# A change to a kernel

A Trainium2 kernel in Tile. Each change is traced through the code before it is run; then its result is given, and at the end why.

## The inputs

From the reference program:

~~~python
D_MODEL = 1024
BATCH = 1
SEQ = 512
DEPTH = 2
N_BRANCH = 4
BRANCH_W = 256
GM_GROUPS = 4
GM_CHUNK = 128
GM_GD = BRANCH_W // GM_GROUPS
POOL_WINDOWS = (2, 4, 8, 16)
POOL_GD = BRANCH_W // len(POOL_WINDOWS)
ATT_HEADS = 4
ATT_HD = BRANCH_W // ATT_HEADS
IDX_HEADS = 4
IDX_HD = 32
TOPK_MAX = 256
Q_BLOCK = 128
REL_BUCKETS = 32
REL_MAX_DIST = 128
CONV_K = 31
D_FF = 2816
EPS = 1e-6
IN_SIZES = (2 * BRANCH_W, BRANCH_W, BRANCH_W, BRANCH_W, BRANCH_W, IDX_HEADS * IDX_HD, IDX_HD, IDX_HEADS, 2 * BRANCH_W, N_BRANCH * D_MODEL)
IN_COLS = 2 * BRANCH_W + 4 * BRANCH_W + IDX_HEADS * IDX_HD + IDX_HD + IDX_HEADS + 2 * BRANCH_W + N_BRANCH * D_MODEL
kernel_name = 'hybrid_gated_parallel_mixers'
_drawn_inputs = setup_inputs
def setup_inputs(seed: int = 0) -> dict:
    key = jax.random.key(seed)
    ks = jax.random.split(key, 24)
    f32 = jnp.float32
    def nrm(k, shape, scale):
        return jax.random.normal(k, shape, f32) * scale
    def gain(k, shape):
        return 1.0 + 0.05 * jax.random.normal(k, shape, f32)
    L, D, C, F = DEPTH, D_MODEL, BRANCH_W, D_FF
    return {
        'x': nrm(ks[0], (BATCH, SEQ, D), 1.0),
        'ffn1_pre_g': gain(ks[1], (L, D)),
        'ffn1_post_g': gain(ks[2], (L, D)),
        'ffn1_w_gu': nrm(ks[3], (L, D, 2 * F), D ** -0.5),
        'ffn1_w_down': nrm(ks[4], (L, F, D), F ** -0.5),
        'mix_pre_g': gain(ks[5], (L, D)),
        'mix_post_g': gain(ks[6], (L, D)),
        'w_in': nrm(ks[7], (L, D, IN_COLS), D ** -0.5),
        'gm_v_g': gain(ks[8], (L, C)),
        'gm_ws': nrm(ks[9], (L, GM_GROUPS, GM_CHUNK, GM_CHUNK), GM_CHUNK ** -0.5),
        'gm_b': 1.0 + 0.1 * jax.random.normal(ks[10], (L, GM_GROUPS, GM_CHUNK), f32),
        'pool_w': nrm(ks[11], (L, len(POOL_WINDOWS), POOL_GD, POOL_GD), POOL_GD ** -0.5),
        'pool_scale': gain(ks[12], (L, C)),
        'conv_dw': nrm(ks[13], (L, CONV_K, C), CONV_K ** -0.5),
        'conv_b': nrm(ks[14], (L, C), 0.02),
        'conv_ln_g': gain(ks[15], (L, C)),
        'conv_ln_b': nrm(ks[16], (L, C), 0.02),
        'w_branch': nrm(ks[17], (L, N_BRANCH, C, D), C ** -0.5),
        'w_out': nrm(ks[18], (L, D, D), D ** -0.5),
        'ffn2_pre_g': gain(ks[19], (L, D)),
        'ffn2_post_g': gain(ks[20], (L, D)),
        'ffn2_w_gu': nrm(ks[21], (L, D, 2 * F), D ** -0.5),
        'ffn2_w_down': nrm(ks[22], (L, F, D), F ** -0.5),
        'rel_bias': nrm(ks[23], (REL_BUCKETS, ATT_HEADS), 0.5),
    }
def setup_inputs(seed=0):
    import zlib
    import numpy as np
    out = dict(_drawn_inputs(seed))
    spreads = {}
    factors = {'gm_v_g': 3.476, 'conv_b': 3.157, 'conv_ln_b': 5.698}
    for name, (base, spread) in spreads.items():
        noise = np.random.default_rng([zlib.crc32(name.encode()), seed]).standard_normal(out[name].shape)
        drawn = base * np.exp(spread * noise) if base else spread * noise
        out[name] = __import__('jax').numpy.asarray(drawn.astype(out[name].dtype))
    for name, factor in factors.items():
        out[name] = (out[name] * factor).astype(out[name].dtype)
    return out
~~~

## The kernel

This version passes the check below. Parts that the changes do not touch are left out, as marked.

~~~python
import math
from contextlib import ExitStack
import numpy as np
import concourse.bass as bass
import concourse.tile as tile
from concourse import mybir
from concourse.masks import make_identity
from concourse._compat import with_exitstack
F32 = mybir.dt.float32
F32R = mybir.dt.float32r
I32 = mybir.dt.int32
AF = mybir.ActivationFunctionType
ALU = mybir.AluOpType
AX = mybir.AxisListType
P = 128
N = 512
D = 1024
KD = D // P
DEPTH = 2
F = 2816
NF = F // P
GROUPS = ((0, 8), (8, 15), (15, 22))
C = 256
EPS = 1e-6
BUCKETS = 32
CONV_K = 31
TOPK = 128
NEG = -1e30
FILL = -3e38
GONE = -3.4e38
HALVES = ((0, 256), (256, 512))
FULL = (0, 512)
TAIL = 4
ACTIVE = 3
V_F1PRE, V_F1POST, V_MPRE, V_MPOST, V_F2PRE, V_F2POST = 0, 8, 16, 24, 32, 40
V_PS, V_CB, V_LG, V_LB, V_DW = 48, 50, 52, 54, 56
NV = 118
T_KI, T_QI, T_Q, T_K, T_V, T_P, T_CZ, T_UV, T_G = 0, 1, 2, 4, 6, 8, 10, 14, 18
NT = 50
class Builder:
    def __init__(self, ctx, tc, a):
        self.tc, self.nc, self.a = tc, tc.nc, a
        self.sb = ctx.enter_context(tc.tile_pool(name="sb", bufs=1))
        self.ps = ctx.enter_context(tc.tile_pool(name="ps", bufs=1, space=bass.MemoryType.PSUM))
        self.n = 0
        self.c6 = -1
        self.bg = []
        self.turn = self.tick = 0
        self.wake = {}
        self.consts()
        self.consts2()
    def t(self, shape, dt, tag, bufs):
        self.n += 1
        return self.sb.tile(shape, dt, name=f"{tag}_{self.n}", tag=tag, bufs=bufs)
    def tmp(self, dt=F32, w=N):
        return self.t([P, w], dt, "t", 12)
    def ring(self, dt=F32R):
        return self.t([P, N], dt, "h", 20)
    def pt(self, tag="mm", shape=(P, N)):
        self.n += 1
        return self.ps.tile(list(shape), F32, name=f"{tag}_{self.n}", tag=tag, bufs={"mm": 4, "at": 2, "st": 2}[tag])
    def cyc(self):
        self.c6 = (self.c6 + 1) % 3
        return self.pt("at" if self.c6 == 0 else "mm")
    def consts(self):
        nc, sb, a = self.nc, self.sb, self.a
        self.xt = [sb.tile([P, N], F32, name=f"x{k}") for k in range(KD)]
        self.vec = sb.tile([P, DEPTH * NV], F32, name="vec")
        nc.sync.dma_start(self.vec, a["vec"])
    def first(self, sub):
        nc = self.nc
        ws = sub.head_weights()
        ws[0]()
        nc.sync.dma_start(self.xt[0], self.a["x"][:, 0, :])
        ws[1]()
        for k in range(1, KD):
            nc.sync.dma_start(self.xt[k], self.a["x"][:, k, :])
        self.split_x(sub.pre, FULL)
        ws[2]()
        ws[3]()
        sub.head(FULL)
        self.pre_sq(FULL)
        self.pre_stats()
    def consts2(self):
        nc, sb = self.nc, self.sb
        self.ident = sb.tile([P, P], F32, name="ident")
        make_identity(nc, self.ident)
        self.ones = sb.tile([P, P], F32, name="ones")
        nc.vector.memset(self.ones, 1.0)
    def late_consts(self):
        nc, sb, a = self.nc, self.sb, self.a
        cm = self.cmask = sb.tile([P, P], F32, name="cmask")
        nc.gpsimd.memset(cm, 0.0)
        nc.gpsimd.affine_select(out=cm, in_=cm, pattern=[[-1, P]], compare_op=ALU.is_ge, fill=FILL,
                                base=0, channel_multiplier=1)
        self.inv = sb.tile([P, 2, 16], F32, name="inv")
        nc.sync.dma_start(self.inv, a["inv"])
        rb = sb.tile([BUCKETS, 4], F32, name="rb")
        nc.sync.dma_start(rb, a["rel_bias"])
        self.rb31 = sb.tile([P, 4], F32, name="rb31")
# ... lines 101 to 110 left out
    def late_consts2(self):
        nc, sb, dr = self.nc, self.sb, self.a["rlin"]
# ... lines 113 to 118 left out
        self.tb = sb.tile([P, 4, 256], F32, name="tb")
# ... lines 120 to 123 left out
    def v(self, l, off, n=1):
        return self.vec[:, l * NV + off:l * NV + off + n]
    def pump(self, ns):
        self.tick += 1
        while ns > 0:
            ready = [g for g in self.bg[:ACTIVE] if self.wake.get(g, 0) <= self.tick]
            if not ready:
                return
            g = ready[self.turn % len(ready)]
            self.turn += 1
            try:
                v = next(g)
                if isinstance(v, tuple):
                    v, k = v
                    self.wake[g] = self.tick + k
                ns -= max(v, 1)
            except StopIteration:
                self.bg.remove(g)
    def finish(self, gs):
        while any(g in self.bg for g in gs):
            self.pump(1000)
    def weights(self, src, n, pool=False):
        nc = self.nc
        raw = self.t([P, 1024], F32, "raw", 2)
        nc.sync.dma_start(raw[:, :n], src)
        h = self.t([P, 1024], F32R, "wH", 4)
        lo = self.t([P, 1024], F32R, "wL", 4)
        nc.scalar.activation(h[:, :n], raw[:, :n], AF.Copy)
        e = nc.gpsimd if pool else nc.vector
        e.tensor_tensor(lo[:, :n], raw[:, :n], h.bitcast(F32)[:, :n], op=ALU.subtract)
        return h, lo
    def split(self, src, h=None, lo=None, cs=FULL, scale=None):
        nc = self.nc
        h = h if h is not None else self.ring()
        lo = lo if lo is not None else self.ring()
        s = slice(*cs)
        if scale is None:
            nc.scalar.activation(h[:, s], src[:, s], AF.Copy)
            nc.vector.tensor_tensor(lo[:, s], src[:, s], h.bitcast(F32)[:, s], op=ALU.subtract)
        else:
            nc.scalar.activation(h[:, s], src[:, s], AF.Copy, scale=scale)
            nc.vector.scalar_tensor_tensor(lo[:, s], src[:, s], scale, h.bitcast(F32)[:, s],
                                           op0=ALU.mult, op1=ALU.subtract)
        return h, lo
    def mm3(self, out, pairs, first=True, last=True):
        self.mm3s([(out, pairs)], first, last)
    def mm3s(self, jobs, first=True, last=True):
        n = len(jobs[0][1])
        order = []
        for ks in (range(n - 1), range(n - 1, n)):
            order += [(k, o) for k in ks for o in ((0, 0), (1, 0))]
            order += [(k, (0, 1)) for k in ks]
        for i, (k, (a, b)) in enumerate(order):
            for out, pairs in jobs:
                w, m = pairs[k]
                self.nc.tensor.matmul(out, w[a], m[b], start=(first and i == 0), stop=(last and i == 3 * n - 1))
    def pairs(self, w, mv, cs):
        s = slice(*cs)
        wh, wl = w
        return [((wh[:, k * P:(k + 1) * P], wl[:, k * P:(k + 1) * P]), (mh[:, s], ml[:, s]))
                for k, (mh, ml) in enumerate(mv)]
    def gemm(self, out, w, mv, cs=FULL):
        self.mm3(out[:, slice(*cs)], self.pairs(w, mv, cs))
    def gemm2(self, outs, ws, mv, cs=FULL):
        for i in range(0, len(outs), 2):
            self.mm3s([(o[:, slice(*cs)], self.pairs(w, mv, cs)) for o, w in zip(outs[i:i + 2], ws[i:i + 2])])
    def rsqrt(self, y, v):
        nc = self.nc
        w = v.shape[-1]
        t = self.t([P, 8], F32, "s8", 8)[:, :w]
        nc.vector.tensor_scalar(t.bitcast(I32), v.bitcast(I32), 1, None, op0=ALU.logical_shift_right)
        nc.vector.tensor_scalar(y.bitcast(I32), t.bitcast(I32), -1.0, float(0x5f3759df), op0=ALU.mult, op1=ALU.add)
        for _ in range(3):
            nc.vector.tensor_tensor(t, y, y, op=ALU.mult)
            nc.vector.scalar_tensor_tensor(t, t, -0.5, v, op0=ALU.mult, op1=ALU.mult)
            nc.vector.scalar_tensor_tensor(y, t, 1.5, y, op0=ALU.add, op1=ALU.mult)
    def s8(self, w):
        return self.t([P, 8], F32, "s8", 8)[:, :w]
    def compact(self, tiles, cs):
        c0, c1 = cs[0] // P, cs[1] // P
        ps = self.pt("st")
        for c in range(c0, c1):
            for i, s in enumerate(tiles):
                self.nc.tensor.matmul(ps[:, c - c0:c - c0 + 1], s[:, c * P:(c + 1) * P], self.ones[:, 0:1],
                                      start=(i == 0), stop=(i == len(tiles) - 1))
        return ps[:, :c1 - c0]
    def diag(self, r, cs):
        c0, c1 = cs[0] // P, cs[1] // P
        dg = self.tmp()
        for c in range(c0, c1):
            self.nc.vector.tensor_scalar(dg[:, c * P:(c + 1) * P], self.ident, r[:, c - c0:c - c0 + 1], None,
                                         op0=ALU.mult)
        return dg
    def spread(self, dg, cs):
        ps = self.pt("st")
        s = slice(*cs)
        self.nc.tensor.matmul(ps[:, s], self.ones, dg[:, s], start=True, stop=True)
        return ps
    def split_x(self, g, cs):
        if cs[0] == 0:
            self.xh = [self.t([P, N], F32R, "xH", 8) for _ in range(KD)]
            self.xl = [self.t([P, N], F32R, "xL", 8) for _ in range(KD)]
        for k in range(KD):
            self.split(self.xt[k], self.xh[k], self.xl[k], cs, scale=self.v(g[0], g[1] + k))
    @property
    def xm(self):
        return list(zip(self.xh, self.xl))
    def pre_sq(self, cs):
        if cs[0] == 0:
            self.sqx = self.tmp()
        for k in range(KD):
            self.sq_add(self.sqx, self.xt[k], cs, k == 0, cs == HALVES[0])
    def pre_stats(self):
        nc = self.nc
        self.rc = self.t([P, 4], F32, "rc", 2)
        self.rb_ = self.t([P, N], F32, "rb_", 1)
        ps = self.compact([self.sqx], FULL)
        ms = self.s8(4)
        nc.vector.tensor_scalar(ms, ps, 1.0 / D, EPS, op0=ALU.mult, op1=ALU.add)
        self.rsqrt(self.rc, ms)
        pb = self.spread(self.diag(self.rc, FULL), FULL)
        nc.scalar.activation(self.rb_, pb, AF.Copy)
    def post_stats(self, sq, cs, half):
        nc = self.nc
        c0 = cs[0] // P
        ps = self.compact([sq], cs)
        w = ps.shape[-1]
        ms, r = self.s8(w), self.s8(w)
        if half:
            rc = self.rc_prev[:, c0:c0 + w]
            t = self.s8(w)
            nc.vector.tensor_tensor(t, rc, rc, op=ALU.mult)
            nc.vector.scalar_tensor_tensor(ms, ps, 1.0 / D, t, op0=ALU.mult, op1=ALU.mult)
            nc.vector.tensor_scalar(ms, ms, EPS, None, op0=ALU.add)
            self.rsqrt(r, ms)
            nc.vector.scalar_tensor_tensor(r, r, 0.5, rc, op0=ALU.mult, op1=ALU.mult)
        else:
            nc.vector.tensor_scalar(ms, ps, 1.0 / D, EPS, op0=ALU.mult, op1=ALU.add)
            self.rsqrt(r, ms)
        return self.spread(self.diag(r, cs), cs)
    def post(self, hs, pb, g, cs, nxt):
        nc = self.nc
        s = slice(*cs)
        for k in range(KD):
            u = self.tmp()
            nc.vector.scalar_tensor_tensor(u[:, s], hs[k][:, s], self.v(g[0], g[1] + k), pb[:, s],
                                           op0=ALU.mult, op1=ALU.mult)
            e = nc.gpsimd if k % 2 else nc.vector
            e.tensor_tensor(self.xt[k][:, s], self.xt[k][:, s], u[:, s], op=ALU.add)
            if nxt is None:
                nc.sync.dma_start(self.a["out"][:, k, s], self.xt[k][:, s])
    def sq_add(self, acc, src, cs, first, pool=False):
        nc = self.nc
        s = slice(*cs)
        if first:
            nc.scalar.activation(acc[:, s], src[:, s], AF.Square)
        else:
            q = self.tmp()
            nc.scalar.activation(q[:, s], src[:, s], AF.Square)
            e = nc.gpsimd if pool else nc.vector
            e.tensor_tensor(acc[:, s], acc[:, s], q[:, s], op=ALU.add)
class FFN:
    half = True
    def __init__(self, b, l, name, pre, post):
        self.b, self.l, self.pre, self.post = b, l, (l, pre), (l, post)
        self.wgu, self.wdn = b.a[name + "_w_gu"], b.a[name + "_w_down"]
    def gu_weights(self, f, pool=False):
        return [self.b.weights(self.wgu[self.l, f, ab], 1024, pool) for ab in range(2)]
    def gu_evac(self, pa, pb):
        b, nc = self.b, self.b.nc
        a1 = b.tmp()
        nc.vector.tensor_tensor(a1, pa, b.rb_, op=ALU.mult)
        nc.scalar.activation(a1, a1, AF.Silu)
        hp = b.tmp()
        nc.vector.tensor_tensor(hp, pb, a1, op=ALU.mult)
        return b.split(hp)
    def head_weights(self):
        self.hw = []
        return [lambda f=f, ab=ab: self.hw.append(self.b.weights(self.wgu[self.l, f, ab], 1024))
                for f in range(2) for ab in range(2)]
    def head(self, cs):
        b = self.b
        if cs[0] == 0:
            if self is not b.subs[0]:
                self.hw = [w for f in range(2) for w in self.gu_weights(f, True)]
            hp = [b.pt() for _ in range(4)]
            self.hp = [hp[:2], hp[2:]]
        b.gemm2(self.hp[0] + self.hp[1], self.hw, b.xm, cs)
    def dn_weights(self, d, f0, f1):
        return self.b.weights(self.wdn[self.l, d, :, f0:f1, :].rearrange("p f c -> p (f c)"), (f1 - f0) * P)
    def rest(self):
        b, nc = self.b, self.b.nc
        b.rc_prev = b.rc
        self.o = [None] * KD
        for gi, (f0, f1) in enumerate(GROUPS):
            if gi and self is b.subs[0]:
                b.late_consts() if gi == 1 else b.late_consts2()
            nxt = b.subs[min(b.subs.index(self) + 1, len(b.subs) - 1)]
            if gi == 1 and isinstance(nxt, Mix):
                nxt.params()
            hm = []
            for f in range(f0, f1):
                if f < 2:
                    pa, pb = self.hp[f]
                else:
                    wa, wb = self.gu_weights(f)
                    pa, pb = b.cyc(), b.cyc()
                    b.gemm(pa, wa, b.xm)
                    b.gemm(pb, wb, b.xm)
                hm.append(self.gu_evac(pa, pb))
            self.hm, self.g = hm, (f0, f1)
            last = gi == len(GROUPS) - 1
            if last:
                self.sq = b.tmp()
            for d in range(KD - TAIL if last else KD):
                w = self.dn_weights(d, f0, f1)
                p = b.cyc()
                b.gemm(p, w, hm)
                if gi == 0:
                    self.o[d] = b.t([P, N], F32, "y", 8)
                    nc.scalar.activation(self.o[d], p, AF.Copy)
                else:
                    nc.vector.tensor_tensor(self.o[d], p, self.o[d], op=ALU.add)
                if last:
                    b.sq_add(self.sq, self.o[d], FULL, d == 0)
    def tail(self, cs):
        b, nc = self.b, self.b.nc
        s = slice(*cs)
        ds = range(KD - TAIL, KD)
        if cs[0] == 0:
            self.tw = [self.dn_weights(d, *self.g) for d in ds]
            self.tp = [b.pt() for d in ds]
        for i, d in enumerate(ds):
            b.gemm(self.tp[i], self.tw[i], self.hm, cs)
            nc.vector.tensor_tensor(self.o[d][:, s], self.tp[i][:, s], self.o[d][:, s], op=ALU.add)
            b.sq_add(self.sq, self.o[d], cs, False)
    def hs(self):
        return self.o
class Mix:
    half = False
    def __init__(self, b, l):
        self.b, self.l, self.pre, self.post = b, l, (l, V_MPRE), (l, V_MPOST)
    def w(self, i, pool=False):
        return self.b.weights(self.b.a["w_in"][self.l, i], 1024, pool)
    def head(self, cs):
        b = self.b
        if cs[0] == 0:
            self.hw = [self.w(i, True) for i in range(4)]
            self.hp = [b.pt() for i in range(4)]
        b.gemm2(self.hp, self.hw, b.xm, cs)
    def params(self):
        b, nc, l, a = self.b, self.b.nc, self.l, self.b.a
        raw = b.t([P, 1024], F32, "raw", 2)
        nc.sync.dma_start(raw[:, :512], a["gm_ws"][l])
        nc.gpsimd.affine_select(out=raw[:, :512], in_=raw[:, :512], pattern=[[0, 4], [1, P]],
                                compare_op=ALU.is_ge, fill=0.0, base=0, channel_multiplier=-1)
        self.wsh = b.t([P, 512], F32R, "wsh", 1)
        self.wsl = b.t([P, 512], F32R, "wsl", 1)
        b.split(raw, self.wsh, self.wsl)
        self.gmb = b.t([P, 2, P], F32, "gmb", 1)
        g = a["gm_b"]
        for j in range(2):
            nc.sync.dma_start(self.gmb[64 * j:64 * j + 64],
                              bass.AP(tensor=g.tensor, offset=g.offset + (l * 4 + j) * P,
                                      ap=[[0, 64], [2 * P, 2], [1, P]]))
        self.vg = b.t([P, C], F32, "vg", 1)
        g = a["gm_v_g"]
        nc.sync.dma_start(self.vg, bass.AP(tensor=g.tensor, offset=g.offset + l * C, ap=[[0, P], [1, C]]))
        raw = b.t([P, 1024], F32, "raw", 2)
        nc.sync.dma_start(raw[:, :256], a["pool_w"][l])
        self.pwh = b.t([P, 256], F32R, "pwh", 1)
        self.pwl = b.t([P, 256], F32R, "pwl", 1)
        b.split(raw, self.pwh, self.pwl, (0, 256))
        self.ln2 = b.t([P, 4], F32, "ln2", 1)
        nc.vector.tensor_scalar(self.ln2, b.v(l, V_LG, 4), 0.5, None, op0=ALU.mult)
    def col(self, i, pool=False):
        b = self.b
        if i < 4:
            return self.hp[i]
        w = self.w(i, i >= T_P)
        p = b.pt("at" if i in (4, 5) else "mm")
        b.gemm(p, w, b.xm)
        return p
    def norm(self, i, out=None, scale=None):
        b, nc = self.b, self.b.nc
        p = self.col(i)
        if i >= T_P:
            b.pump(3000)
        z = b.tmp() if out is None else out
        if scale is None:
            nc.vector.tensor_tensor(z, p, b.rb_, op=ALU.mult)
        else:
            nc.vector.scalar_tensor_tensor(z, p, scale, b.rb_, op0=ALU.mult, op1=ALU.mult)
        return z
    def rest(self):
# ... lines 419 to 473 left out
        self.ym = []
        b.finish(pool)
        self.gates(1, self.b1, 5000)
        b.finish(gmlp)
# ... lines 478 to 481 left out
        self.gates(2, self.b2, 5000)
        self.o = [None] * KD
        self.sq = b.tmp()
        for d0 in range(0, KD - TAIL, 2):
            ds = range(d0, d0 + 2)
            w = [b.weights(b.a["w_out"][l, d], 1024, True) for d in ds]
            p = [b.cyc() for d in ds]
            b.gemm2(p, w, self.ym)
            for i, d in enumerate(ds):
                self.o[d] = b.t([P, N], F32, "y", 8)
                nc.scalar.activation(self.o[d], p[i], AF.Copy)
                b.sq_add(self.sq, self.o[d], FULL, d == 0)
    def tail(self, cs):
        b, nc = self.b, self.b.nc
        s = slice(*cs)
        ds = range(KD - TAIL, KD)
        if cs[0] == 0:
            self.tw = [b.weights(b.a["w_out"][self.l, d], 1024) for d in ds]
            self.tp = [b.pt() for d in ds]
            for d in ds:
                self.o[d] = b.t([P, N], F32, "y", 8)
        for i, d in enumerate(ds):
            b.gemm(self.tp[i], self.tw[i], self.ym, cs)
            nc.scalar.activation(self.o[d][:, s], self.tp[i][:, s], AF.Copy)
            b.sq_add(self.sq, self.o[d], cs, False)
    def hs(self):
        return self.o
    def gates(self, n, br, ns):
        b, nc, l = self.b, self.b.nc, self.l
        for d in range(KD):
            if d % 4 == 0:
                w = b.weights(b.a["w_branch"][l, n, d // 4], 1024)
            pz = self.col(T_G + n * KD + d)
            th = b.tmp()
            nc.vector.tensor_tensor(th, pz, b.rb_, op=ALU.mult)
            nc.scalar.activation(th, th, AF.Tanh, scale=0.5)
            pp = b.pt()
            c = (d % 4) * P
            b.mm3(pp, [((w[0][:, k * 512 + c:k * 512 + c + P], w[1][:, k * 512 + c:k * 512 + c + P]), br[k])
                       for k in range(2)])
            if self.y[d] is None:
                self.y[d] = b.t([P, N], F32, "y", 8)
                nc.vector.scalar_tensor_tensor(self.y[d], th, 1.0, pp, op0=ALU.add, op1=ALU.mult)
            else:
                nc.vector.scalar_tensor_tensor(th, th, 1.0, pp, op0=ALU.add, op1=ALU.mult)
                e = nc.vector if n == 2 else nc.gpsimd
                e.tensor_tensor(self.y[d], self.y[d], th, op=ALU.add)
            if n == 2:
                self.ym.append(b.split(self.y[d], scale=0.5))
            b.pump(ns)
    def pool(self, zs):
        b, nc, l = self.b, self.b.nc, self.l
        self.b1 = []
# ... lines 535 to 558 left out
    def gmlp(self, zv, u):
# ... lines 560 to 591 left out
        for pr in range(2):
            mx = b.tmp()
            for cp in range(2):
# ... lines 595 to 600 left out
                for j in range(2):
                    q = slice(64 * j, 64 * j + 64)
                    nc.vector.tensor_tensor(
                        mx[q, cp * 256:(cp + 1) * 256].rearrange("p (c t) -> p c t", c=2),
                        p[q].rearrange("p (c g t) -> p c g t", c=2, g=2)[:, :, j, :],
                        self.gmb[q, pr:pr + 1, :].to_broadcast([64, 2, P]), op=ALU.add)
            nc.vector.tensor_tensor(mx, mx, u[pr], op=ALU.mult)
            self.b0.append(b.split(mx))
            yield 2600, 1
    def conv(self):
        b, nc, l = self.b, self.b.nc, self.l
        acc = []
        for j in range(2):
            a = b.t([P, N], F32, "ca", 2)
            hp = self.hpad[j]
            dw = lambda t: b.v(l, V_DW + t * 2 + j)
            nc.vector.tensor_scalar(a, hp[:, 0:N], dw(0), b.v(l, V_CB + j), op0=ALU.mult, op1=ALU.add)
            yield 450
            for t in range(1, CONV_K):
                nc.vector.scalar_tensor_tensor(a, hp[:, t:t + N], dw(t), a, op0=ALU.mult, op1=ALU.add)
                if t % 2 == 0:
                    yield 1360
            acc.append(a)
        both = b.tmp()
        nc.gpsimd.tensor_tensor(both, acc[0], acc[1], op=ALU.add)
        yield 0, 1
        ps = b.compact([both], FULL)
        mu = b.s8(4)
        nc.vector.tensor_scalar(mu, ps, 1.0 / C, None, op0=ALU.mult)
        dg = b.diag(mu, FULL)
        yield 500, 1
        pb = b.spread(dg, FULL)
        sq = []
        for j in range(2):
            nc.vector.tensor_tensor(acc[j], acc[j], pb, op=ALU.subtract)
            q = b.tmp()
            nc.scalar.activation(q, acc[j], AF.Square)
            sq.append(q)
        nc.gpsimd.tensor_tensor(sq[0], sq[0], sq[1], op=ALU.add)
        yield 1200, 1
        ps = b.compact([sq[0]], FULL)
        ms, r = b.s8(4), b.s8(4)
        nc.vector.tensor_scalar(ms, ps, 1.0 / C, EPS, op0=ALU.mult, op1=ALU.add)
        b.rsqrt(r, ms)
        dg = b.diag(r, FULL)
        yield 1500, 1
        pb = b.spread(dg, FULL)
        self.b3 = []
        for j in range(2):
            nc.vector.tensor_tensor(acc[j], acc[j], pb, op=ALU.mult)
            nc.vector.tensor_scalar(acc[j], acc[j], self.ln2[:, j:j + 1], self.ln2[:, 2 + j:3 + j],
                                    op0=ALU.mult, op1=ALU.add)
            th = b.tmp()
            nc.scalar.activation(th, acc[j], AF.Tanh)
            nc.vector.scalar_tensor_tensor(th, th, 1.0, acc[j], op0=ALU.add, op1=ALU.mult)
            self.b3.append(b.split(th))
            yield 2300
    def scores(self, i):
        b, nc = self.b, self.b.nc
        W = (i + 1) * P
# ... lines 661 to 676 left out
    def attention(self, i, sc):
        b, nc = self.b, self.b.nc
        W = (i + 1) * P
# ... lines 680 to 693 left out
        for pr in range(2):
# ... lines 695 to 733 left out
            for j in range(2):
                q = slice(64 * j, 64 * j + 64)
                nc.scalar.activation(oh[q, blk], po[q, j * P:(j + 1) * P], AF.Copy)
                nc.vector.tensor_tensor(ol[q, blk], po[q, j * P:(j + 1) * P], oh.bitcast(F32)[q, blk],
                                        op=ALU.subtract)
            yield 400
        self.busy = False
@with_exitstack
def body(ctx: ExitStack, tc: tile.TileContext, a):
    b = Builder(ctx, tc, a)
    subs = b.subs = []
    for l in range(DEPTH):
        subs += [FFN(b, l, "ffn1", V_F1PRE, V_F1POST), Mix(b, l), FFN(b, l, "ffn2", V_F2PRE, V_F2POST)]
    lo, hi = HALVES
    b.first(subs[0])
    for s, nxt in zip(subs, subs[1:] + [None]):
        s.rest()
        s.tail(lo)
        pb = b.post_stats(s.sq, lo, s.half)
        b.post(s.hs(), pb, s.post, lo, nxt)
        if nxt:
            b.split_x(nxt.pre, lo)
        s.tail(hi)
        pb = b.post_stats(s.sq, hi, s.half)
        if nxt:
            nxt.head(lo)
            b.pre_sq(lo)
        b.post(s.hs(), pb, s.post, hi, nxt)
        if nxt:
            b.split_x(nxt.pre, hi)
            nxt.head(hi)
            b.pre_sq(hi)
            b.pre_stats()
def _buckets():
    n = np.arange(-127, 257)[::-1][1:]
    n = np.maximum(255 - np.arange(384), 0).astype(np.int32)
    large = 16 + (np.log(np.maximum(n, 1).astype(np.float32) / np.float32(16)) / np.float32(math.log(128 / 16))
                  * np.float32(16)).astype(np.int32)
    return np.where(n < 16, n, np.minimum(large, 31))
def _layout(x, ffn1_pre_g, ffn1_post_g, ffn1_w_gu, ffn1_w_down, mix_pre_g, mix_post_g, w_in,
            gm_v_g, gm_ws, gm_b, pool_w, pool_scale, conv_dw, conv_b, conv_ln_g, conv_ln_b,
            w_branch, w_out, ffn2_pre_g, ffn2_post_g, ffn2_w_gu, ffn2_w_down, rel_bias):
    L = DEPTH
    o = {}
    o["x"] = x[0].reshape(N, KD, P).transpose(2, 1, 0)
    def cols(v, n):
        return v.reshape(L, n, P).transpose(2, 0, 1)
# ... lines 781 to 788 left out
        w_in, np.cumsum([512, 256, 256, 256, 256, 128, 32, 4, 512]), axis=2)
# ... lines 790 to 808 left out
def kernel(**inputs):
# ... lines 810 to 814 left out
    a = {k[3:-5]: nc.dram_tensor(k, v.shape, mybir.dt.from_np(v.dtype), kind="ExternalInput").ap()
         for k, v in arrays.items()}
    a["out"] = nc.dram_tensor("out_0_dram", (P, KD, N), F32, kind="ExternalOutput").ap()
    a["rlin"] = nc.dram_tensor("rlin", (4, 384), F32, kind="Internal").ap()
# ... lines 819 to 824 left out
~~~

## The check

Each version is built for the chip and then run in the instruction-level simulator with its race detector on. The run must end, and the outputs must be finite and agree with the reference within bounds. A version can fail by a data race, a semaphore race, a deadlock, NaN or inf, wrong values, a read of memory that it has not written, or a refusal by the build. The simulator fills memory that was never written with NaN and refuses most reads of bytes that still belong to an earlier tile. Tile gives a tile its slot at its first write; tiles of one tag take their slots in the order in which the code first writes them, while other ready work may be reordered; a deadlock over slots is found when the kernel is built. The race detector takes semaphore waits and drains, with what follows from them, as order. Queue order serves between TensorE's matmuls and transposes, except in the row-tile case below; on another engine it does not order a compute instruction's write after an earlier compute instruction's read, whatever the distance. It also counts as data races, when nothing orders them, two engines on one PSUM bank and 32-partition quadrant, reads included; two matmuls from different row tiles of one tiling mode into one bank and quadrant; and two Pool instructions in which different Q7 cores both read or both write the same 16 partitions, the cores being counted from each operand's start partition. A wait on an engine's compute instruction covers its earlier compute instructions. Most reads of SBUF or PSUM bytes last written under another tensor's name are refused, padding included.

## Change 1, to the kernel above

~~~diff
--- before.py
+++ after.py
@@ -45,7 +45,9 @@
         self.n = 0
         self.c6 = -1
         self.bg = []
-        self.turn = self.tick = 0
+        self.turn = self.tick = self.pe = 0
+        self.due = []
+        self.pinned = False
         self.wake = {}
         self.consts()
         self.consts2()
@@ -60,8 +62,8 @@
         self.n += 1
         return self.ps.tile(list(shape), F32, name=f"{tag}_{self.n}", tag=tag, bufs={"mm": 4, "at": 2, "st": 2}[tag])
     def cyc(self):
-        self.c6 = (self.c6 + 1) % 3
-        return self.pt("at" if self.c6 == 0 else "mm")
+        self.c6 = (self.c6 + 1) % 6
+        return self.pt("at" if self.c6 < 2 else "mm")
     def consts(self):
         nc, sb, a = self.nc, self.sb, self.a
         self.xt = [sb.tile([P, N], F32, name=f"x{k}") for k in range(KD)]
@@ -75,12 +77,14 @@
         ws[1]()
         for k in range(1, KD):
             nc.sync.dma_start(self.xt[k], self.a["x"][:, k, :])
+        self.new_x()
         self.split_x(sub.pre, FULL)
         ws[2]()
         ws[3]()
         sub.head(FULL)
         self.pre_sq(FULL)
-        self.pre_stats()
+        sub.ahead_weights()
+        self.pre_stats(sub)
     def consts2(self):
         nc, sb = self.nc, self.sb
         self.ident = sb.tile([P, P], F32, name="ident")
@@ -142,16 +146,31 @@
     def finish(self, gs):
         while any(g in self.bg for g in gs):
             self.pump(1000)
-    def weights(self, src, n, pool=False):
+    def weights(self, src, n, pool=False, ring=False, raw=None):
         nc = self.nc
-        raw = self.t([P, 1024], F32, "raw", 2)
+        raw = raw or self.t([P, 1024], F32, "raw", 2)
         nc.sync.dma_start(raw[:, :n], src)
+        if ring:
+            hs, ls = [], []
+            for i in range(2):
+                h, lo = self.ring(), self.ring()
+                r = raw[:, i * N:(i + 1) * N]
+                nc.scalar.activation(h, r, AF.Copy)
+                nc.gpsimd.tensor_tensor(lo, r, h.bitcast(F32), op=ALU.subtract)
+                hs.append(h)
+                ls.append(lo)
+            return hs, ls
         h = self.t([P, 1024], F32R, "wH", 4)
         lo = self.t([P, 1024], F32R, "wL", 4)
-        nc.scalar.activation(h[:, :n], raw[:, :n], AF.Copy)
+        self.pin(nc.scalar.activation(h[:, :n], raw[:, :n], AF.Copy))
         e = nc.gpsimd if pool else nc.vector
-        e.tensor_tensor(lo[:, :n], raw[:, :n], h.bitcast(F32)[:, :n], op=ALU.subtract)
+        self.pin(e.tensor_tensor(lo[:, :n], raw[:, :n], h.bitcast(F32)[:, :n], op=ALU.subtract))
         return h, lo
+    def pin(self, ins):
+        if self.pinned:
+            self.tc.keep_in_program_order(ins)
+    def spare(self, i):
+        return self.t([P, 2 * N], F32, "ca", 1) if i == 1 else None
     def split(self, src, h=None, lo=None, cs=FULL, scale=None):
         nc = self.nc
         h = h if h is not None else self.ring()
@@ -165,6 +184,12 @@
             nc.vector.scalar_tensor_tensor(lo[:, s], src[:, s], scale, h.bitcast(F32)[:, s],
                                            op0=ALU.mult, op1=ALU.subtract)
         return h, lo
+    def after(self, ns, fn):
+        self.due.append((self.pe + ns, len(self.due), fn))
+        self.due.sort()
+    def run_due(self, ever=False):
+        while self.due and (ever or self.due[0][0] <= self.pe):
+            self.due.pop(0)[2]()
     def mm3(self, out, pairs, first=True, last=True):
         self.mm3s([(out, pairs)], first, last)
     def mm3s(self, jobs, first=True, last=True):
@@ -174,19 +199,21 @@
             order += [(k, o) for k in ks for o in ((0, 0), (1, 0))]
             order += [(k, (0, 1)) for k in ks]
         for i, (k, (a, b)) in enumerate(order):
+            self.run_due()
             for out, pairs in jobs:
                 w, m = pairs[k]
+                self.pe += m[b].shape[-1] / 2.4 + 2.5
                 self.nc.tensor.matmul(out, w[a], m[b], start=(first and i == 0), stop=(last and i == 3 * n - 1))
     def pairs(self, w, mv, cs):
         s = slice(*cs)
-        wh, wl = w
-        return [((wh[:, k * P:(k + 1) * P], wl[:, k * P:(k + 1) * P]), (mh[:, s], ml[:, s]))
-                for k, (mh, ml) in enumerate(mv)]
+        def part(t, k):
+            return t[k // 4][:, k % 4 * P:(k % 4 + 1) * P] if isinstance(t, list) else t[:, k * P:(k + 1) * P]
+        return [((part(w[0], k), part(w[1], k)), (mh[:, s], ml[:, s])) for k, (mh, ml) in enumerate(mv)]
     def gemm(self, out, w, mv, cs=FULL):
         self.mm3(out[:, slice(*cs)], self.pairs(w, mv, cs))
-    def gemm2(self, outs, ws, mv, cs=FULL):
-        for i in range(0, len(outs), 2):
-            self.mm3s([(o[:, slice(*cs)], self.pairs(w, mv, cs)) for o, w in zip(outs[i:i + 2], ws[i:i + 2])])
+    def gemms(self, outs, ws, mv, cs=FULL, n=2):
+        for i in range(0, len(outs), n):
+            self.mm3s([(o[:, slice(*cs)], self.pairs(w, mv, cs)) for o, w in zip(outs[i:i + n], ws[i:i + n])])
     def rsqrt(self, y, v):
         nc = self.nc
         w = v.shape[-1]
@@ -220,11 +247,11 @@
         self.nc.tensor.matmul(ps[:, s], self.ones, dg[:, s], start=True, stop=True)
         return ps
     def split_x(self, g, cs):
-        if cs[0] == 0:
-            self.xh = [self.t([P, N], F32R, "xH", 8) for _ in range(KD)]
-            self.xl = [self.t([P, N], F32R, "xL", 8) for _ in range(KD)]
         for k in range(KD):
             self.split(self.xt[k], self.xh[k], self.xl[k], cs, scale=self.v(g[0], g[1] + k))
+    def new_x(self):
+        self.xh = [self.t([P, N], F32R, "xH", 8) for _ in range(KD)]
+        self.xl = [self.t([P, N], F32R, "xL", 8) for _ in range(KD)]
     @property
     def xm(self):
         return list(zip(self.xh, self.xl))
@@ -233,7 +260,7 @@
             self.sqx = self.tmp()
         for k in range(KD):
             self.sq_add(self.sqx, self.xt[k], cs, k == 0, cs == HALVES[0])
-    def pre_stats(self):
+    def pre_stats(self, sub):
         nc = self.nc
         self.rc = self.t([P, 4], F32, "rc", 2)
         self.rb_ = self.t([P, N], F32, "rb_", 1)
@@ -241,8 +268,9 @@
         ms = self.s8(4)
         nc.vector.tensor_scalar(ms, ps, 1.0 / D, EPS, op0=ALU.mult, op1=ALU.add)
         self.rsqrt(self.rc, ms)
-        pb = self.spread(self.diag(self.rc, FULL), FULL)
-        nc.scalar.activation(self.rb_, pb, AF.Copy)
+        dg = self.diag(self.rc, FULL)
+        self.after(5600, lambda: nc.scalar.activation(self.rb_, self.spread(dg, FULL), AF.Copy))
+        sub.ahead()
     def post_stats(self, sq, cs, half):
         nc = self.nc
         c0 = cs[0] // P
@@ -260,18 +288,69 @@
         else:
             nc.vector.tensor_scalar(ms, ps, 1.0 / D, EPS, op0=ALU.mult, op1=ALU.add)
             self.rsqrt(r, ms)
-        return self.spread(self.diag(r, cs), cs)
-    def post(self, hs, pb, g, cs, nxt):
+        return self.diag(r, cs)
+    def post(self, s, cs, nxt):
+        dg = self.post_stats(s.sq, cs, s.half)
+        first = cs == HALVES[0]
+        self.steps = self.post_steps(s, cs, nxt, dg)
+        self.after(4300, self.step)
+    def step(self):
+        ns = next(self.steps, None)
+        if ns is not None:
+            self.after(ns, self.step)
+    def post_steps(self, s, cs, nxt, dg):
         nc = self.nc
-        s = slice(*cs)
+        c = slice(*cs)
+        first = cs == HALVES[0]
+        pb = self.spread(dg, cs)
+        if first and nxt:
+            self.new_x()
+            self.sqx = self.tmp()
         for k in range(KD):
             u = self.tmp()
-            nc.vector.scalar_tensor_tensor(u[:, s], hs[k][:, s], self.v(g[0], g[1] + k), pb[:, s],
-                                           op0=ALU.mult, op1=ALU.mult)
-            e = nc.gpsimd if k % 2 else nc.vector
-            e.tensor_tensor(self.xt[k][:, s], self.xt[k][:, s], u[:, s], op=ALU.add)
+            self.pin(nc.vector.scalar_tensor_tensor(u[:, c], s.o[k][:, c], self.v(s.post[0], s.post[1] + k), pb[:, c],
+                                op0=ALU.mult, op1=ALU.mult))
+            e = nc.gpsimd if k % 2 and not first else nc.vector
+            self.pin(e.tensor_tensor(self.xt[k][:, c], self.xt[k][:, c], u[:, c], op=ALU.add))
             if nxt is None:
-                nc.sync.dma_start(self.a["out"][:, k, s], self.xt[k][:, s])
+                nc.sync.dma_start(self.a["out"][:, k, c], self.xt[k][:, c])
+            else:
+                g = self.v(nxt.pre[0], nxt.pre[1] + k)
+                self.pin(nc.scalar.activation(self.xh[k][:, c], self.xt[k][:, c], AF.Copy, scale=g))
+                yield 600
+        if nxt is None:
+            return
+        for k in range(KD):
+            g = self.v(nxt.pre[0], nxt.pre[1] + k)
+            self.pin(nc.vector.scalar_tensor_tensor(self.xl[k][:, c], self.xt[k][:, c], g, self.xh[k].bitcast(F32)[:, c],
+                                op0=ALU.mult, op1=ALU.subtract))
+            yield 0
+        for k in range(KD):
+            self.sq_add(self.sqx, self.xt[k], cs, k == 0, first)
+            yield 0
+    def boundary(self, s, nxt):
+        lo, hi = HALVES
+        s.tail_weights()
+        self.pinned = True
+        if nxt:
+            nxt.head_begin()
+        for cs in HALVES:
+            for i in range(TAIL):
+                s.tail(i, cs)
+                if nxt and cs == hi:
+                    nxt.head_weight(i)
+            if cs == lo:
+                self.after(900, lambda: self.post(s, lo, nxt))
+        self.run_due(True)
+        self.after(900, lambda: self.post(s, hi, nxt))
+        if nxt:
+            self.after(3000, nxt.ahead_weights)
+            nxt.head(lo)
+        self.run_due(True)
+        self.pinned = False
+        if nxt:
+            nxt.head(hi)
+            self.pre_stats(nxt)
     def sq_add(self, acc, src, cs, first, pool=False):
         nc = self.nc
         s = slice(*cs)
@@ -299,16 +378,30 @@
         return b.split(hp)
     def head_weights(self):
         self.hw = []
+        self.banks()
         return [lambda f=f, ab=ab: self.hw.append(self.b.weights(self.wgu[self.l, f, ab], 1024))
                 for f in range(2) for ab in range(2)]
+    def banks(self):
+        b = self.b
+        self.hp = [[b.pt(g) for _ in range(2)] for g in ("at", "mm")]
+        b.c6 = -1
+    def head_begin(self):
+        self.hw = [self.b.weights(self.wgu[self.l, 0, 0], 1024, ring=self.b.subs.index(self) % 3 == 2)]
+    def head_weight(self, i):
+        if i:
+            self.hw.append(self.b.weights(self.wgu[self.l, i // 2, i % 2], 1024, True, raw=self.b.spare(i)))
+        if i == TAIL - 1:
+            self.banks()
     def head(self, cs):
         b = self.b
-        if cs[0] == 0:
-            if self is not b.subs[0]:
-                self.hw = [w for f in range(2) for w in self.gu_weights(f, True)]
-            hp = [b.pt() for _ in range(4)]
-            self.hp = [hp[:2], hp[2:]]
-        b.gemm2(self.hp[0] + self.hp[1], self.hw, b.xm, cs)
+        b.gemms(self.hp[0] + self.hp[1], self.hw, b.xm, cs, 2 if cs == FULL else 4)
+    def ahead_weights(self):
+        self.aw = self.gu_weights(2)
+    def ahead(self):
+        b = self.b
+        self.hp.append([b.pt() for _ in range(2)])
+        for p, w in zip(self.hp[2], self.aw):
+            b.gemm(p, w, b.xm)
     def dn_weights(self, d, f0, f1):
         return self.b.weights(self.wdn[self.l, d, :, f0:f1, :].rearrange("p f c -> p (f c)"), (f1 - f0) * P)
     def rest(self):
@@ -323,7 +416,7 @@
                 nxt.params()
             hm = []
             for f in range(f0, f1):
-                if f < 2:
+                if f < 3:
                     pa, pb = self.hp[f]
                 else:
                     wa, wb = self.gu_weights(f)
@@ -346,31 +439,42 @@
                     nc.vector.tensor_tensor(self.o[d], p, self.o[d], op=ALU.add)
                 if last:
                     b.sq_add(self.sq, self.o[d], FULL, d == 0)
-    def tail(self, cs):
+    def tail_weights(self):
+        b = self.b
+        ds = range(KD - TAIL, KD)
+        self.tw = [self.dn_weights(d, *self.g) for d in ds]
+        self.tp = [b.pt() for d in ds]
+    def tail(self, i, cs):
         b, nc = self.b, self.b.nc
-        s = slice(*cs)
-        ds = range(KD - TAIL, KD)
-        if cs[0] == 0:
-            self.tw = [self.dn_weights(d, *self.g) for d in ds]
-            self.tp = [b.pt() for d in ds]
-        for i, d in enumerate(ds):
-            b.gemm(self.tp[i], self.tw[i], self.hm, cs)
-            nc.vector.tensor_tensor(self.o[d][:, s], self.tp[i][:, s], self.o[d][:, s], op=ALU.add)
-            b.sq_add(self.sq, self.o[d], cs, False)
-    def hs(self):
-        return self.o
+        s, d = slice(*cs), KD - TAIL + i
+        b.gemm(self.tp[i], self.tw[i], self.hm, cs)
+        nc.vector.tensor_tensor(self.o[d][:, s], self.tp[i][:, s], self.o[d][:, s], op=ALU.add)
+        b.sq_add(self.sq, self.o[d], cs, False)
 class Mix:
     half = False
     def __init__(self, b, l):
         self.b, self.l, self.pre, self.post = b, l, (l, V_MPRE), (l, V_MPOST)
-    def w(self, i, pool=False):
-        return self.b.weights(self.b.a["w_in"][self.l, i], 1024, pool)
+    def w(self, i, pool=False, raw=None):
+        return self.b.weights(self.b.a["w_in"][self.l, i], 1024, pool, raw=raw)
+    def head_begin(self):
+        self.hw = [self.b.weights(self.b.a["w_in"][self.l, 0], 1024, ring=True)]
+    def head_weight(self, i):
+        b = self.b
+        if i:
+            self.hw.append(self.w(i, True, b.spare(i)))
+        if i == TAIL - 1:
+            self.hp = [b.pt(g) for g in ("at", "at", "mm", "mm")]
+            b.c6 = -1
     def head(self, cs):
         b = self.b
-        if cs[0] == 0:
-            self.hw = [self.w(i, True) for i in range(4)]
-            self.hp = [b.pt() for i in range(4)]
-        b.gemm2(self.hp, self.hw, b.xm, cs)
+        b.gemms(self.hp, self.hw, b.xm, cs, 4)
+    def ahead_weights(self):
+        self.aw = [self.w(i) for i in (4, 5)]
+    def ahead(self):
+        b = self.b
+        for w in self.aw:
+            self.hp.append(b.pt())
+            b.gemm(self.hp[-1], w, b.xm)
     def params(self):
         b, nc, l, a = self.b, self.b.nc, self.l, self.b.a
         raw = b.t([P, 1024], F32, "raw", 2)
@@ -398,10 +502,10 @@
         nc.vector.tensor_scalar(self.ln2, b.v(l, V_LG, 4), 0.5, None, op0=ALU.mult)
     def col(self, i, pool=False):
         b = self.b
-        if i < 4:
+        if i < 6:
             return self.hp[i]
         w = self.w(i, i >= T_P)
-        p = b.pt("at" if i in (4, 5) else "mm")
+        p = b.pt()
         b.gemm(p, w, b.xm)
         return p
     def norm(self, i, out=None, scale=None):
@@ -486,26 +590,24 @@
             ds = range(d0, d0 + 2)
             w = [b.weights(b.a["w_out"][l, d], 1024, True) for d in ds]
             p = [b.cyc() for d in ds]
-            b.gemm2(p, w, self.ym)
+            b.gemms(p, w, self.ym)
             for i, d in enumerate(ds):
                 self.o[d] = b.t([P, N], F32, "y", 8)
                 nc.scalar.activation(self.o[d], p[i], AF.Copy)
                 b.sq_add(self.sq, self.o[d], FULL, d == 0)
-    def tail(self, cs):
+    def tail_weights(self):
+        b = self.b
+        ds = range(KD - TAIL, KD)
+        self.tw = [b.weights(b.a["w_out"][self.l, d], 1024) for d in ds]
+        self.tp = [b.pt() for d in ds]
+        for d in ds:
+            self.o[d] = b.t([P, N], F32, "y", 8)
+    def tail(self, i, cs):
         b, nc = self.b, self.b.nc
-        s = slice(*cs)
-        ds = range(KD - TAIL, KD)
-        if cs[0] == 0:
-            self.tw = [b.weights(b.a["w_out"][self.l, d], 1024) for d in ds]
-            self.tp = [b.pt() for d in ds]
-            for d in ds:
-                self.o[d] = b.t([P, N], F32, "y", 8)
-        for i, d in enumerate(ds):
-            b.gemm(self.tp[i], self.tw[i], self.ym, cs)
-            nc.scalar.activation(self.o[d][:, s], self.tp[i][:, s], AF.Copy)
-            b.sq_add(self.sq, self.o[d], cs, False)
-    def hs(self):
-        return self.o
+        s, d = slice(*cs), KD - TAIL + i
+        b.gemm(self.tp[i], self.tw[i], self.ym, cs)
+        nc.scalar.activation(self.o[d][:, s], self.tp[i][:, s], AF.Copy)
+        b.sq_add(self.sq, self.o[d], cs, False)
     def gates(self, n, br, ns):
         b, nc, l = self.b, self.b.nc, self.l
         for d in range(KD):
@@ -610,8 +712,9 @@
     def conv(self):
         b, nc, l = self.b, self.b.nc, self.l
         acc = []
+        ca = b.t([P, 2 * N], F32, "ca", 1)
         for j in range(2):
-            a = b.t([P, N], F32, "ca", 2)
+            a = ca[:, j * N:(j + 1) * N]
             hp = self.hpad[j]
             dw = lambda t: b.v(l, V_DW + t * 2 + j)
             nc.vector.tensor_scalar(a, hp[:, 0:N], dw(0), b.v(l, V_CB + j), op0=ALU.mult, op1=ALU.add)
@@ -744,26 +847,10 @@
     subs = b.subs = []
     for l in range(DEPTH):
         subs += [FFN(b, l, "ffn1", V_F1PRE, V_F1POST), Mix(b, l), FFN(b, l, "ffn2", V_F2PRE, V_F2POST)]
-    lo, hi = HALVES
     b.first(subs[0])
     for s, nxt in zip(subs, subs[1:] + [None]):
         s.rest()
-        s.tail(lo)
-        pb = b.post_stats(s.sq, lo, s.half)
-        b.post(s.hs(), pb, s.post, lo, nxt)
-        if nxt:
-            b.split_x(nxt.pre, lo)
-        s.tail(hi)
-        pb = b.post_stats(s.sq, hi, s.half)
-        if nxt:
-            nxt.head(lo)
-            b.pre_sq(lo)
-        b.post(s.hs(), pb, s.post, hi, nxt)
-        if nxt:
-            b.split_x(nxt.pre, hi)
-            nxt.head(hi)
-            b.pre_sq(hi)
-            b.pre_stats()
+        b.boundary(s, nxt)
 def _buckets():
     n = np.arange(-127, 257)[::-1][1:]
     n = np.maximum(255 - np.arange(384), 0).astype(np.int32)
~~~

### Trace

1. The diff in order.
- `__init__` adds `pe`, `due`, `pinned`. `cyc` becomes 2 "at" then 4 "mm".
- `first` calls `new_x`, `ahead_weights`, `pre_stats(sub)`.
- `weights` gains `ring` (four "h" tiles) and `raw`. `pin` calls `tc.keep_in_program_order`. `spare` gives a "ca" tile.
- `after`/`run_due` run closures between matmuls. `pairs` takes lists, and `gemms` takes a group size.
- `split_x` loses its allocations. `pre_stats` defers the `rb_` spread. `post` hands its steps to the generator `post_steps`, and `boundary` replaces the loop body after `s.rest()`.
- FFN and Mix get `head_begin`, `head_weight`, `ahead_weights`, `ahead` and a per-index `tail`.
- `f < 3` and `i < 6` read `hp`. `conv` uses one [P, 1024] "ca" tile.

2. `cyc` and PSUM. Totals stay at 4 mm + 2 at + 2 st = 8 banks of 2 KiB. For FFN, `banks` gives `hp[0]` two "at" and `hp[1]` two "mm", and `ahead` takes two more "mm". The tail's `tp` holds all four "mm". `hp[1]` is first written in `head(lo)`, after every `tail(i, hi)` has been issued, and the evacuation of `tp[0]`, `tp[1]` needs nothing from the head. This closes. After `c6 = -1` the first `cyc` pair asks for "at", which the evacuation of f = 0 frees.

3. List weights. `part(t, k)` returns `t[k // 4][:, k % 4 * P:...]`. For k = 0, 3, 4, 7 this is tile 0 columns 0:128, tile 0 columns 384:512, tile 1 columns 0:128, tile 1 columns 384:512. The writes are `raw[:, i * N:(i + 1) * N]` for i = 0, 1, so the mapping matches. The Pool subtraction reads and writes SBUF only, which the Trainium skill (PSUM page) requires of GpSimd.

4. "h" slots, 20. After an FFN, `hm` holds 7 pairs = 14, plus 4 = 18. After Mix, `ym` holds 16, plus 4 = 20. Both fit.

5. Do the closures run on time? After FFN, a half tail gemm is 21 matmuls of 256/2.4 + 2.5 = 109.2, about 2293, and four make about 9170. `post(lo)` fires near 900 and its first step near 5200. Eight steps of 600 run past the tails, and `run_due(True)` drains the rest before `head(lo)`. So `xh`/`xl` low halves are written before they are read. `self.steps` is replaced only after that drain. High steps run inside `head(lo)` or in the second `run_due(True)`, before `head(hi)`. The halves 0:256 and 256:512 are disjoint.

6. `rb_`: due at +5600. `ahead` issues 2 gemms of 24 matmuls at 215.8, about 10360, so the closure fires in the second gemm, before `rest` reads `rb_`. `sqx` is complete before `compact`. Can the sort compare two functions on a tie? `ahead_weights` is due at +3000 while the post step is due past +5200, so those times differ.

7. "ca": 1 × 4096 bytes replaces 2 × 2048, so there is no growth. `spare(1)` is written after `rest` has finished the conv, and its two readers release it before the next conv writes it. `raw or self.t(...)` receives None or a tile.

8. "wH" and "wL" slots, 4 each. `tail_weights` fills all four. With `ring=True`, `hw[0]` sits in "h", and `hw[1..3]` take three "wH" slots as `tw[0..2]` are released after `tail(i, hi)`. The fourth is released after `tail(3, hi)`. For the FFN at index 3, 3 % 3 = 0, so `ring` is false and `hw[0..3]` take all four.
Can `hw[0]` in that case get its slot? It needs `tw[0]` released by `tail(0, hi)`. That gemm needs only `tp[0]`, `tw[0]` and `hm`, none of which comes from a later pinned instruction. This closes if unpinned VectorE work, the evacuation of `tp[0]`, may pass the pinned `hw[0]` subtraction.

9. Now `ahead_weights`. `self.after(3000, nxt.ahead_weights)` fires inside `head(lo)` with `pinned` still True. It makes two `weights` with `ring` false. At the first boundary (FFN to Mix) "wH" holds `hw[1], hw[2], hw[3]`, so `aw[0]` takes the fourth slot and `aw[1]` would be the fifth tile. When is a slot released? `hw[1..3]` are read by `nxt.head(lo)` and again by `nxt.head(hi)`, all four outputs interleaved, so none is free before the `head(hi)` matmuls that read it finish.

10. What does `head(hi)` need? It reads `xh[k][:, 256:512]`. These are written by `self.pin(nc.scalar.activation(self.xh[k][:, c], ...))` in the high steps. `post(hi)` fires after +900 and its first step 4300 later, past +5200. `aw[1]`'s ScalarE copy into "wH" was issued near +3000, also through `self.pin`. So on ScalarE the pinned order is `aw[0]` copy, `aw[1]` copy, then `xh[0]` high through `xh[7]` high.

11. The loop closes as follows. The `aw[1]` copy waits for a "wH" slot, and the slot waits for `head(hi)`. `head(hi)` waits for `xh` high, and the `xh` high copy is kept behind the `aw[1]` copy. Does a free slot exist elsewhere? No: four buffers, three `hw` and one `aw`. The same count holds for "wL" on VectorE, where pinned `aw[1]` stands before pinned `xl` high. At index 3 it is tighter, since even `aw[0]` has no slot. In `first` the same call is harmless: `pinned` is False and `head(FULL)` is already issued.

12. The remaining doubt is the meaning of `keep_in_program_order`, whose body is not shown. If it only biases priority, the scheduler may pass the blocked copy and the cycle vanishes. If it fixes the order of these instructions on their engine, as its name says, the cycle holds on every schedule.

13. Left-out lines: the order in which `rest` consumes `hp[0..5]` against further "mm" requests is not shown, nor are the "at" users in `attention`. No verdict rests on them.

14. Weighing. Data flow, halves, banks and list weights close. Tile orders the accesses, so a race is unlikely. The one serious finding is the fifth "wH" tile, pinned ahead of the `xh` high writes that its own slot release depends on. It would be met at build time at the first boundary. The forecast is a slot deadlock, with real uncertainty from the unseen pin semantics.

Verdict before the run: it deadlocks (chance of passing: 40 in 100).

### Result

The version deadlocked.

~~~text
DeadlockException: Deadlock detected!
Tile ln2_1808_10305 (needed by I-10306, InstTensorScalarPtr from kernel.py::502) is waiting for a slot of tag 'ln2' of pool 'sb' (bufs=1); all of that tag's slots are held by ln2_179_1038.
Tile cv_2264_12853 (needed by I-12854, InstMemset from kernel.py::564) is waiting for a slot of tag 'cv' of pool 'sb' (bufs=2); all of that tag's slots are held by cv_639_3593, cv_667_3725.
Tile gmb_1803_10294 (needed by I-10295, InstDMACopy from kernel.py::490) is waiting for a slot of tag 'gmb' of pool 'sb' (bufs=1); all of that tag's slots are held by gmb_174_1027.
Tile vg_1804_10297 (needed by I-10298, InstDMACopy from kernel.py::495) is waiting for a slot of tag 'vg' of pool 'sb' (bufs=1); all of that tag's slots are held by vg_175_1030.
Tile wH_495_2834 (needed by I-2836, InstActivation from kernel.py::165) is waiting for a slot of tag 'wH' of pool 'sb' (bufs=4); all of that tag's slots are held by wH_438_2622, wH_463_2684, wH_470_2727, wH_492_2828.
Tile raw_547_3223 (needed by I-3224, InstDMACopy from kernel.py::152) is waiting for a slot of tag 'raw' of pool 'sb' (bufs=2); all of that tag's slots are held by raw_494_2832, raw_542_3190.
If the tiles on a line above must be live at the same time, raise bufs= for their tag or give some of them another tag.
  line 906, in kernel: with tile.TileContext(nc) as tc:
~~~

## Trying a fix

Steps 9 to 11 found it. `wH_495` is `aw[1]`; its four holders are `hw[1]` to `hw[3]` (438, 463, 470) and `aw[0]` (492). The repair tried here keeps `aw` out of the pinned order ahead of the high `xh` and `xl` writes that `head(hi)` needs.

~~~diff
--- before.py
+++ after.py
@@ -345,5 +345,4 @@
         self.after(900, lambda: self.post(s, hi, nxt))
         if nxt:
-            self.after(3000, nxt.ahead_weights)
             nxt.head(lo)
         self.run_due(True)
@@ -351,4 +350,5 @@
         if nxt:
             nxt.head(hi)
+            nxt.ahead_weights()
             self.pre_stats(nxt)
     def sq_add(self, acc, src, cs, first, pool=False):
~~~

The `aw` splits now follow `head(hi)` unpinned, as in `first`, so every reader of `hw` precedes the fifth request for `wH` and `wL`. `ahead` still finds both pairs, and no slot count grows. The remaining risk is index 3, where pinned `hw[0]` needs a slot that `tail(0, hi)` frees; the halted build may also have hidden a later fault. Chance of passing: 77 in 100.

The patched version passed the check.

The patched version passes, which bears out that `aw` pinned ahead of the high writes made the cycle; it was not run on a chip. For the check the patch cures the fault: no slot count changes, and only the `aw` splits lose their pin. The later place and the lost pin were not tried apart. It gives up the request for the `aw` weights during `head(lo)`. The boundary into index 3 shares the moved call, so it is mended too, and the risk raised there did not show. Neither hunk was tested alone.

## Why change 1 failed

Where no slot is free, a first write that must keep its place on an engine may not stand before a pinned write on that engine on which the release of its own slot depends. The slot rule comes from the check's text. That `keep_in_program_order` fixes the order is read from its name and fits both runs, as its body is not printed. Before the change nothing was pinned, and the weights now in `aw` were requested after `head(hi)`: those for f = 2 in `rest`, and those of Mix for 4 and 5, where the build stopped, in `col`.

On a chip. The build stops while the instructions are being ordered, so no program exists and nothing reaches a chip.

The trace in hindsight. The forecast was right, and by the real cause. Steps 9 to 11 decided it, and they hold.

Recounted: 21 × 109.2 is about 2293, and 48 × 215.8 is about 10360.

Step 12 rested on a guess about `keep_in_program_order`; the deadlock, and the pass once `aw` was requested after `head(hi)` without a pin, support the strict reading. Steps 2 and 7 lean partly on left-out lines of `rest`, and step 13 leaves bank use there open. The second place, index 3 with `ring` false, was not reached by the message. The patched version still has `ring` false there, but its `aw` requests come after `head(hi)` and are not pinned, and it passes.

To carry over. When a change keeps instructions in program order, count the tag's live tiles at each pinned first write, prefetches included. Where no slot is free, check that the write does not stand before a pinned write on the same engine that the release of its slot depends on.
